# A change to a kernel

A Trainium2 kernel in raw Bass. Each change is traced through the code before it is run; then its result is given, and at the end why.

## The inputs

From the reference program:

~~~python
D_MODEL = 1024
BATCH = 1
SEQ = 1024
DEPTH = 2
A_HEADS = 4
A_HEAD_DIM = 64
A_WIDTH = A_HEADS * 2 * A_HEAD_DIM
Q_BLOCK = 128
B_WIDTH = 512
B_GROUPS = 4
B_GROUP_DIM = B_WIDTH // B_GROUPS
B_CHUNK = 128
C_HEADS = 8
C_HEAD_DIM = 64
C_WIDTH = C_HEADS * C_HEAD_DIM
C_PATTERNS = ((128, 1), (512, 4), (2048, 16))
C_BLOCK = 128
N_BRANCH = 3
BRANCH_WIDTH = 512
IN_COLS = 4 * A_WIDTH + 3 * B_WIDTH + 4 * C_WIDTH + N_BRANCH * D_MODEL
ROPE_THETA = 500000.0
ROPE_FRAC = 4
EPS = 1e-6
N_META = 16
D_MIX = 1024
FOURIER_HEADS = 4
FOURIER_HEAD_DIM = 64
D_FOURIER = FOURIER_HEADS * FOURIER_HEAD_DIM
POOL_WINDOWS = (2, 4, 8, 16)
N_POOL_GROUPS = 4
POOL_GROUP_DIM = 64
D_POOL = N_POOL_GROUPS * POOL_GROUP_DIM
MLA_HEADS = 4
QK_NOPE_DIM = 128
QK_ROPE_DIM = 64
V_HEAD_DIM = 128
D_ATTN = MLA_HEADS * V_HEAD_DIM
Q_LORA_RANK = 384
KV_LORA_RANK = 256
ROPE_THETA_2 = 10000.0
QUERY_BLOCK = 128
NORM_EPS = 1e-6
_drawn_inputs = setup_inputs
def setup_inputs(seed=0):
    out = dict(first_inputs(seed))
    for name, value in second_inputs(seed + 1).items():
        if name != "x":
            out[name + "_2"] = value
    return out
def setup_inputs(seed=0):
    import zlib
    import numpy as np
    out = dict(_drawn_inputs(seed))
    spreads = {}
    factors = {'lam_q1': 2.75,
     'lam_k1': 3.082,
     'lam_q2': 3.207,
     'subln_g': 4.276,
     'sgu_ln_g': 7.336,
     'sgu_ln_b': 8.0,
     'norm_w_2': 4.424,
     'pool_scale_2': 8.0,
     'q_norm_w_2': 8.0,
     'kv_norm_w_2': 8.0,
     'final_norm_w_2': 2.832}
    for name, (base, spread) in spreads.items():
        noise = np.random.default_rng([zlib.crc32(name.encode()), seed]).standard_normal(out[name].shape)
        drawn = base * np.exp(spread * noise) if base else spread * noise
        out[name] = __import__('jax').numpy.asarray(drawn.astype(out[name].dtype))
    for name, factor in factors.items():
        out[name] = (out[name] * factor).astype(out[name].dtype)
    return out
~~~

## The kernel

This version passes the check below. Parts that the changes do not touch are left out, as marked.

~~~python
import math
from contextlib import ExitStack
import numpy as np
import concourse.bass as bass
from concourse import mybir
F32 = mybir.dt.float32
F32R = mybir.dt.float32r
I32 = mybir.dt.int32
ALU = mybir.AluOpType
ACT = mybir.ActivationFunctionType
AX = mybir.AxisListType
P = 128
D = 1024
S = 1024
META = 16
L2 = S + META
DEPTH = 2
# ... lines 18 to 30 left out
COL = {"aq": 0, "ak": 512, "av": 1024, "az": 1536, "bu": 2048, "bv": 2560, "bz": 3072,
# ... lines 32 to 36 left out
TC1 = [(0, 512), (512, 512)]
# ... lines 38 to 44 left out
NR = 3
NS = 2
ENGINES = ("pe", "act", "dve", "pool", "sp")
class Engine:
# ... lines 49 to 51 left out
    def wait(self, *marks):
        for m in marks:
            if isinstance(m, list):
                self.wait(*m)
            elif m is not None:
                self.queue.append((m, None, 0))
        return self
    def do(self, fn, sem=None, step=1):
        sem = sem or self.name
        self.counts[sem] = self.counts.get(sem, 0) + step
        self.queue.append((sem, fn, step))
        return (sem, self.counts[sem])
    def dma(self, sem, out, in_):
        return self.do(lambda e: e.dma_start(out, in_), sem, 16)
    def now(self):
        return (self.name, self.counts[self.name])
    def replay(self, eng, sems):
        waited = {}
        for at, fn, step in self.queue:
# ... lines 71 to 74 left out
            else:
                fn(eng).then_inc(sems[at], step)
class Shared:
    pass
def state(nc, t, order, stop):
    env = Shared()
    env.counts = {}
    env.pe, env.act, env.dve, env.pool, env.sp = (Engine(n, env.counts) for n in ENGINES)
    env.engine = {"dve": env.dve, "pool": env.pool}
    env.nc, env.t, env.order, env.stop = nc, t, order, stop
    env.used = []
    env.loaded = 0
    env.weights_split, env.weights_used, env.stage_split = {}, {}, {}
    env.bank = 0
    env.bank_emptied = [None, None]
    env.pt_emptied = None
# ... lines 91 to 96 stand in the diff
    size = int(np.prod(shape[1:])) * 4
    end = off + (size + 31) // 32 * 32
    assert end <= 229344, (name, end)
    env.offset[name] = end
    return env.nc.alloc_sbuf_tensor_at(name, list(shape), dt, offset=off)
def alloc(env):
# ... lines 103 to 105 left out
    env.h0 = o
    env.H = (at(env, "Hhi", o, [P, 8, S], F32R), at(env, "Hlo", o + 32768, [P, 8, S], F32R))
    env.ob = at(env, "ob", o + 65536, [P, P])
    o += 66560
    env.y0 = o
    env.Y = (at(env, "Yhi", o, [P, 4, L2], F32R), at(env, "Ylo", o + 16640, [P, 4, L2], F32R))
    env.X = at(env, "X", o, [P, 8, L2])
    o += 33280
    env.stage = [at(env, f"stage{i}", o + 4096 * i, [P, 1024]) for i in range(NS)]
    o += 4096 * NS
    env.W = []
# ... lines 117 to 119 left out
    env.ident = at(env, "ident", o, [P, P])
    o += 512
    env.ones = at(env, "ones", o, [P, P])
    o += 512
    env.vec = at(env, "vec", o, [P, 128])
    o += 512
    env.st = at(env, "st", o, [P, 192])
    o += 768
    env.free0 = o
    env.pj = [nc.alloc_psum_tensor(f"pj{i}", (P, 512), F32) for i in range(2)]
    env.pS = nc.alloc_psum_tensor("pS", (P, 2048), F32)
# ... lines 131 to 136 stand in the diff
    src = env.t["wstream"][c, :, 0:n]
    got = env.sp.wait(env.stage_split.get(c - NS)).dma(f"w{s}", stage, src)
    th = env.pool.wait(got, env.weights_used.get(c - NR)).do(lambda e: e.tensor_scalar(hi, stage, 1.0, 0.0, ALU.mult, ALU.add))
    tl = env.pool.wait(th).do(lambda e: e.tensor_tensor(lo, stage, hi.bitcast(F32), ALU.subtract))
    env.stage_split[c] = tl
    env.weights_split[c] = tl
def weights(env, key):
    i = len(env.used)
    env.used.append(key)
    if env.order is not None:
        assert env.order[i] == key
        while env.loaded <= min(i + NR - 1, len(env.order) - 1):
            load(env, env.loaded)
            env.loaded += 1
    return i, env.W[i % NR], env.weights_split.get(i)
def passes(env, ps, w, r, ks, first=True, last=True):
    todo = []
    for wa, ra in ks:
        todo += [(wa(w[0]), ra(r[0])), (wa(w[0]), ra(r[1])), (wa(w[1]), ra(r[0]))]
    def fn(e):
        for i, (a, b) in enumerate(todo):
            m = e.matmul(ps, a, b, start=first and i == 0, stop=last and i == len(todo) - 1)
        return m
    return fn
def unit(env, w, koff, K, r, t0, n, *waits):
    b = env.bank
    env.bank = 1 - b
    ks = [(lambda x, k=k: x[:, koff + k * P:koff + k * P + P], lambda x, k=k: x[:, k, t0:t0 + n])
          for k in range(K)]
    ps = env.pj[b][:, 0:n]
    tok = env.pe.wait(env.bank_emptied[b], *waits).do(passes(env, ps, w, r, ks))
    return b, ps, tok
def chunk(env, key, tcs, evac, koff=0, K=8, r=None, rtok=None):
    box = {}
    def one(i):
        if i == 0:
            box["w"] = weights(env, key)
        ci, w, wt = box["w"]
        t0, n = tcs[i]
        toks = rtok if rtok is not None else env.h_ready
        b, ps, tok = unit(env, w, koff, K, r or env.H, t0, n, wt, toks[i])
        if i == len(tcs) - 1:
            env.weights_used[ci] = tok
        env.bank_emptied[b] = evac(ps, tok, i, t0, n)
    return [lambda i=i: one(i) for i in range(len(tcs))]
def run(env, units):
    for u in units:
        u()
def fill(env, n=1):
    for _ in range(n):
        if env.fillers:
            env.fillers.pop(0)()
def split(env, src, hi, lo, *waits, eng="dve", scale=None):
    th = env.act.wait(*waits).do(lambda e: e.activation(hi, src, ACT.Copy, scale=1.0 if scale is None else scale))
    if scale is None:
        return env.engine[eng].wait(th, *waits).do(lambda e: e.tensor_tensor(lo, src, hi.bitcast(F32), ALU.subtract))
    return env.dve.wait(th, *waits).do(lambda e: e.scalar_tensor_tensor(out=lo, in0=src, scalar=scale, in1=hi.bitcast(F32),
                                                           op0=ALU.mult, op1=ALU.subtract))
def rstd(env, acc, acctok, tiles, count, diag, RS, *waits):
    st = env.st
# ... lines 197 to 200 left out
        for i, (t0, n) in enumerate(tiles):
# ... lines 202 to 204 left out
    parts = [(slice(0, full), slice(0, nfull))]
# ... lines 206 to 210 left out
    env.po_emptied = tv
# ... lines 212 to 215 left out
    for i, (t0, n) in enumerate(tiles):
        td.append(env.dve.wait(tp, *waits).do(lambda e, i=i, n=n: e.tensor_scalar(
            diag[0:n, i, 0:n], env.ident[0:n, 0:n], st[0:n, 16 + i:17 + i], None, ALU.mult)))
    env.diag_built = td[-1]
# ... lines 220 to 223 left out
        ps = env.pj[env.bank]
        bi = env.bank
        env.bank = 1 - bi
# ... lines 227 to 232 left out
        tok = env.pe.wait(td[i:i + len(tl)], env.bank_emptied[bi]).do(bc)
        t0 = tl[0][0]
        n = sum(x for _, x in tl)
        tc = env.act.wait(tok, *waits).do(lambda e, ps=ps, t0=t0, n=n: e.activation(RS[:, t0:t0 + n], ps[:, 0:n], ACT.Copy))
        env.bank_emptied[bi] = tc
# ... lines 238 to 240 left out
def normalise(env, X, x_ready, RS, rtok, tcs, gain, tmps, *waits):
    rel = [None] * len(tmps)
    env.h_ready = []
    n_ = 0
    for t0, n in tcs:
        toks = []
        for k in range(8):
            i = n_ % len(tmps)
            n_ += 1
            tmp = tmps[i][:, 0:n]
# ... lines 251 to 253 left out
            rel[i] = split(env, tmp, env.H[0][:, k, t0:t0 + n], env.H[1][:, k, t0:t0 + n], a, *waits,
# ... lines 255 to 257 left out
def alloc1(env):
    o = env.free0
    env.cos = at(env, "cos", o, [P, S]); o += 4096
    env.sin = at(env, "sin", o, [P, S]); o += 4096
    env.mask = {"a": at(env, "mA", o, [P, S]), "c": at(env, "mC", o + 4096, [P, S])}; o += 8192
    env.s1 = o
    env.qk = {n: (at(env, f"{n}hi", o + 8192 * i, [P, S], F32R), at(env, f"{n}lo", o + 8192 * i + 4096, [P, S], F32R))
               for i, n in enumerate("qk")}
    o += 16384
    env.V = [at(env, f"V{i}", o + 4096 * i, [P, 8, P]) for i in range(2)]; o += 8192
    env.Z = at(env, "Z", o, [P, S]); o += 4096
    env.tmp = [at(env, f"tmp{i}", o + 2048 * i, [P, 512]) for i in range(4)]; o += 8192
    env.Pm = [[at(env, f"P{i}{m}", o + 8192 * i + 4096 * m, [P, S]) for m in range(2)] for i in range(2)]
    o += 16384
    env.PT = [at(env, f"PT{m}", o + 4096 * m, [P, 8, P]) for m in range(2)]; o += 8192
    o = env.s1
    env.U = at(env, "U", o, [P, 4, S]); o += 16384
    env.VT = at(env, "VT", o, [P, 4, S]); o += 16384
    env.bt = [at(env, f"bt{i}", o + 2048 * i, [P, 512]) for i in range(6)]; o += 12288
    env.vb = (at(env, "vbhi", o, [P, 512], F32R), at(env, "vblo", o + 2048, [P, 512], F32R)); o += 4096
    env.wc = (at(env, "wchi", o, [P, 4, P], F32R), at(env, "wclo", o + 2048, [P, 4, P], F32R)); o += 4096
    env.brow = [at(env, f"brow{i}", o + 2048 * i, [P, 512]) for i in range(3)]; o += 6144
    o = env.s1
# ... lines 281 to 287 stand in the diff
    env.acc = at(env, "acc1", o, [P, S]); o += 4096
    env.sq = [at(env, f"sq1{i}", o + 2048 * i, [P, 512]) for i in range(2)]; o += 4096
    o = env.s1
    env.posi = at(env, "posi", o, [P, S], I32)
    env.ang = [at(env, f"ang{i}", o + 4096 * (i + 1), [P, S]) for i in range(5)]
    env.lam = at(env, "lam", o + 24576, [P, DEPTH, 4, 64])
    env.lamt = at(env, "lamt", o + 24576 + 2048, [P, 64])
def phase(env):
    env.ph = [e.now() for e in (env.pe, env.act, env.dve, env.pool) if e.queue]
    return env.ph
def prologue(env):
    t = env.t
    env.diag_built = None
    env.ph = None
    c = [env.sp.dma("c0", env.ident[:, :], t["c_ident"]), env.sp.dma("c0", env.vec[:, :], t["c_vec"])]
    o1 = env.dve.do(lambda e: e.memset(env.ones[:, :], 1.0))
    env.const = [c[-1], o1]
def tables(env):
    t, st, vec = env.t, env.st, env.vec
# ... lines 307 to 310 left out
    x = env.dve.wait(d, env.const).do(lambda e: e.tensor_copy(posf[:, :], env.posi[:, :]))
    x = env.dve.wait(x).do(lambda e: e.tensor_scalar(a[:, :], posf[:, :], vec[:, 16:17], None, ALU.mult))
    out = []
    for quarter, dst in ((0.0, env.sin), (0.25, env.cos)):
        y = env.dve.wait(x, out).do(lambda e, q=quarter: e.tensor_scalar(k[:, :], a[:, :], 1.0 / TWO_PI, q, ALU.mult, ALU.add))
        y = env.dve.wait(y).do(lambda e: e.tensor_scalar(ks[:, :], k[:, :], MAGIC, None, ALU.add))
# ... lines 317 to 347 left out
        lt.append(env.dve.wait(env.const).do(lambda e, l=l: e.tensor_scalar(
            vec[:, 48 + l:49 + l], vec[:, 50 + l:51 + l], 0.5 * (1.0 - LAM_INIT[l]), None, ALU.mult)))
    env.nlam = [st[:, 64 + 4 * l + 3:64 + 4 * l + 4] for l in range(DEPTH)]
    env.tabtok = [tabs, lt]
def loadmasks(env):
    env.masktok = [env.sp.wait(env.ph).dma("c3", env.mask["a"][:, :], env.t["c_masks"][0, :, :]),
                    env.sp.wait(env.ph).dma("c3", env.mask["c"][:, :], env.t["c_masks"][1, :, :])][-1]
def first_x(env):
    d = None
    toks = []
# ... lines 358 to 360 left out
    env.x_ready = toks
def square(env, k, i, t0, n, xo, tok):
    src = env.X[:, k, xo + t0:xo + t0 + n]
    if k == 0:
        env.acctok[i] = env.act.wait(tok, env.ph).do(lambda e: e.activation(env.acc[:, t0:t0 + n], src, ACT.Square))
# ... lines 366 to 368 left out
    a = env.act.wait(tok, env.sq_added[s], env.ph).do(lambda e: e.activation(env.sq[s][:, 0:n], src, ACT.Square))
    env.acctok[i] = env.dve.wait(a, env.acctok[i]).do(lambda e: e.tensor_tensor(
        env.acc[:, t0:t0 + n], env.acc[:, t0:t0 + n], env.sq[s][:, 0:n], ALU.add))
    env.sq_added[s] = env.acctok[i]
def squares(env, toks, xo, tcs):
    env.acctok = {}
    env.sq_added = [None, None]
    env.sqn = 0
    for k in range(8):
        for i, (t0, n) in enumerate(tcs):
            square(env, k, i, t0, n, xo, toks[k])
def norm1(env, l):
    ph = phase(env)
    rt = rstd(env, env.acc, list(env.acctok.values()), [(i * P, P) for i in range(8)], D, env.diag, env.RS, ph)
    normalise(env, env.X, env.x_ready, env.RS, rt, TC1, lambda k: env.vec[:, 32 + 8 * l + k:33 + 8 * l + k],
                   env.ntmp, ph)
    phase(env)
def evac_qk(env, name, scale, rel):
    hi, lo = env.qk[name]
# ... lines 388 to 438 stand in the diff
    key = lambda n, j: ("in1", l, COL[br + n] + j * P)
    def qk_units(j, rel):
# ... lines 441 to 447 stand in the diff
    qktok, l_cols = {}, {}
    stat = lambda s: 96 + 12 * (s % 8)
    def scores(s):
        nonlocal s_read
        j, qb = steps[s]
        nk = (qb + 1) * P
        qhi, khi = env.qk["q"], env.qk["k"]
        toks = []
        for m in range(2):
            r = slice(64 * m, 64 * m + 64)
            def fn(e, r=r, m=m, nk=nk, qb=qb):
                for c0 in range(0, nk, 512):
                    n = min(512, nk - c0)
                    out = env.pS[:, 1024 * m + c0:1024 * m + c0 + n]
                    for i, (a, b) in enumerate(((0, 0), (0, 1), (1, 0))):
                        x = e.matmul(out, qhi[a][r, qb * P:qb * P + P], khi[b][r, c0:c0 + n],
                                     start=i == 0, stop=i == 2)
                return x
            toks.append(env.pe.wait(s_read[m], env.qktok["q"][qb // 4], env.qktok["k"][0], env.qktok["k"][1] if qb >= 4 else None).do(fn))
        qktok[s] = toks
    def soft(s):
        j, qb = steps[s]
# ... lines 470 to 473 left out
        for m in range(2):
            p = env.Pm[s % 2][m][:, 0:nk]
            tt.append(env.dve.wait(qktok[s][m], p_used[s % 2][m], env.masktok, env.ph).do(lambda e, p=p, m=m, b=b, nk=nk, qb=qb: e.tensor_tensor_reduce(
# ... lines 477 to 484 left out
    def combine(s):
        b = stat(s)
        j, qb = steps[s]
        nk = (qb + 1) * P
        r = env.dve.wait(l_cols[s]).do(lambda e: e.reciprocal(st[:, b + 4:b + 6], st[:, b + 2:b + 4]))
        if diff:
            x = env.dve.wait(r, env.tabtok).do(lambda e: e.tensor_scalar(st[:, b + 6:b + 7], st[:, b + 5:b + 6], env.nlam[l],
                                                         st[:, b + 2:b + 3], ALU.mult, ALU.mult))
            p0, p1 = (env.Pm[s % 2][m][:, 0:nk] for m in range(2))
            x = env.dve.wait(x).do(lambda e: e.scalar_tensor_tensor(
                out=p0, in0=p1, scalar=st[:, b + 6:b + 7], in1=p0, op0=ALU.mult, op1=ALU.add))
            p_used[s % 2][1] = x
# ... lines 497 to 596 stand in the diff
    ph = env.ph
    rows = [env.sp.wait(ph).dma("c4", env.brow[i][:, :], t["brows"][l, i:i + 1, :].to_broadcast([P, 512])) for i in range(3)][-1]
    d = env.sp.wait(ph).dma("c5", bt[4][:, :], t["sguT"][l, :, :])
    a = env.pool.wait(d).do(lambda e: e.affine_select(
        out=bt[4][:, :].rearrange("p (g t) -> p g t", g=4), in_=bt[4][:, :].rearrange("p (g t) -> p g t", g=4),
        compare_op=ALU.is_ge, fill=0.0, base=0, pattern=[[0, 4], [1, P]], channel_multiplier=-1))
    weights_split = split(env, bt[4][:, :].rearrange("p (g t) -> p g t", g=4), env.wc[0][:, :, :], env.wc[1][:, :, :], a, ph)
    bt_used = [None] * 6
    gn = [0]
    key = lambda n, j: ("in1", l, COL["b" + n] + j * P)
    vtok = [[None] * 2 for _ in range(4)]
    utok = [[None] * 2 for _ in range(4)]
    def gelu(dst, toks, j):
        def evac(ps, tok, i, t0, n):
# ... lines 611 to 613 left out
            x = env.act.wait(tok, bt_used[2 * g], ph).do(lambda e: e.activation(a[:, :], ps, ACT.Square))
            x = env.dve.wait(x).do(lambda e: e.tensor_scalar(a[:, :], a[:, :], GELU_A, 1.0, ALU.mult, ALU.add))
            x = env.dve.wait(x, bt_used[2 * g + 1], ph).do(lambda e: e.tensor_tensor(b[:, :], a[:, :], ps, ALU.mult))
            bt_used[2 * g] = x
            x = env.act.wait(x).do(lambda e: e.activation(b[:, :], b[:, :], ACT.Tanh, scale=GELU_C))
# ... lines 619 to 623 left out
    def gate(j):
        def evac(ps, tok, i, t0, n):
# ... lines 626 to 642 left out
    mtok = [[], []]
    lrel = [weights_split]
    for n in range(8):
        c = slice(n * P, n * P + P)
        def tr(e, c=c):
            for g in range(4):
                x = e.transpose(pt[:, g * P:g * P + P], env.VT[:, g, c], env.ident[:, :])
            return x
# ... lines 651 to 661 left out
        env.pt_emptied = x
        x = env.pool.wait(x, rows).do(lambda e, w=w: e.tensor_tensor(w[:, :], w[:, :], env.brow[0][:, :], ALU.mult))
        x = env.pool.wait(x).do(lambda e, w=w: e.tensor_tensor(w[:, :], w[:, :], env.brow[1][:, :], ALU.add))
# ... lines 665 to 674 left out
        vb_used = env.pe.wait(x, weights_split, env.po_emptied).do(mix)
# ... lines 676 to 678 left out
        env.po_emptied = x
        mtok[n // 4].append(x)
    fill(env, 99)
    env.ytok = [[], []]
    for i, (t0, n) in enumerate(TC1):
        for j in range(4):
            w = bt[4 + j % 2]
            x = env.dve.wait(mtok[i], utok[j][i], bt_used[4 + j % 2]).do(lambda e, w=w, j=j, t0=t0, n=n: e.scalar_tensor_tensor(
                out=w[:, :], in0=env.VT[:, j, t0:t0 + n], scalar=0.25, in1=env.U[:, j, t0:t0 + n],
                op0=ALU.mult, op1=ALU.mult))
            x = split(env, w[:, :], env.Y[0][:, j, t0:t0 + n], env.Y[1][:, j, t0:t0 + n], x, env.y_free)
            bt_used[4 + j % 2] = x
# ... lines 691 to 743 stand in the diff
    if final:
        env.h_ready = h_ready
def output1(env, l):
    ph = phase(env)
    xo = META if l == DEPTH - 1 else 0
    env.acctok, env.sq_added, env.sqn = {}, [None, None], 0
    ring_added = [[], []]
    env.x_ready = []
    env.restok = []
    src = env.t["xT"] if l == 0 else env.t["xres"]
    for e_ in range(8):
        ring = env.xr[e_ % 2]
        ld = env.sp.wait(ring_added[e_ % 2], env.resready[e_], ph).dma(f"r{e_ % 2}", ring[:, :], src[e_, :, :])
        toks = []
        def evac(ps, tok, i, t0, n, e_=e_, ring=ring, ld=ld, toks=toks):
            x = env.dve.wait(tok, ld, ph).do(lambda e: e.tensor_tensor(env.X[:, e_, xo + t0:xo + t0 + n], ps, ring[:, t0:t0 + n],
                                                         ALU.add))
            square(env, e_, i, t0, n, xo, x)
            toks.append(x)
            return x
# ... lines 764 to 766 left out
        if l + 1 < DEPTH:
            env.restok.append(env.sp.wait(toks).dma(f"t{e_ % 2}", env.t["xres"][e_, :, :], env.X[:, e_, 0:S]))
    env.resready = env.restok
# ... lines 770 to 773 left out
    env.resready = [None] * 8
    env.y_free = None
    for l in range(DEPTH):
        norm1(env, l)
        env.mb_stored = [None, None]
        env.mtok = [None] * 8
        env.y_free = env.ph + list(env.restok) if l else env.ph
# ... lines 781 to 796 left out
    env.H = (at(env, "H2hi", h, [P, 8, L2], F32R), at(env, "H2lo", h + 33280, [P, 8, L2], F32R))
    env.YA = (at(env, "YAhi", h, [P, 4, L2], F32R), at(env, "YAlo", h + 16640, [P, 4, L2], F32R))
    o = h + 33280
    env.qn = (at(env, "qnhi", o, [P, L2], F32R), at(env, "qnlo", o + 4160, [P, L2], F32R)); o += 8320
    env.qr = (at(env, "qrhi", o, [P, L2], F32R), at(env, "qrlo", o + 4160, [P, L2], F32R)); o += 8320
    env.kn = (at(env, "knhi", o, [P, L2], F32R), at(env, "knlo", o + 4160, [P, L2], F32R)); o += 8320
    v0 = at(env, "V20", o, [P, 9, P]); o += 4608
    env.yt2 = at(env, "yt2", o, [P, 352]); o += 1408
    env.rt = [at(env, f"rt{i}", o + 1056 * i, [P, 260]) for i in range(2)]
    o = env.free0
    env.cos2 = at(env, "cos2", o, [P, L2]); o += 4160
    env.sin2 = at(env, "sin2", o, [P, L2]); o += 4160
    env.s2 = o
    env.X2 = at(env, "X2", o, [P, 8, L2]); o += 33280
    env.xr2 = [at(env, f"xr2{i}", o + 4160 * i, [P, L2]) for i in range(2)]; o += 8320
    env.acc2 = at(env, "acc2", o, [P, L2]); o += 4160
    env.sq2 = [at(env, f"sq2{i}", o + 1056 * i, [P, 260]) for i in range(2)]; o += 2112
    env.RS2 = at(env, "RS2", o, [P, L2]); o += 4160
    env.diag2 = at(env, "diag2", o, [P, 9, 116]); o += 4192
# ... lines 816 to 854 left out
def square2(env, X, k, i, t0, n, tok):
    src = X[:, k, t0:t0 + n]
# ... lines 857 to 893 left out
def fourier_pool(env, l):
    t, st, po = env.t, env.st, env.po
# ... lines 896 to 917 left out
    def evac_f(i):
        def evac(ps, tok, c, t0, n):
            x = env.act.wait(tok, ph).do(lambda e: e.activation(env.Fx[i][:, t0:t0 + n], ps, ACT.Copy))
            ftok[i].append(x)
            return x
# ... lines 923 to 927 left out
        def evac(ps, tok, c, t0, n):
            x = env.act.wait(tok, ph).do(lambda e: e.activation(env.PX[i][:, 8 + t0:8 + t0 + n], ps, ACT.Copy))
            ptok[i].append(x)
            return x
# ... lines 932 to 1042 left out
        def evac(ps, tok, c, t0, n):
            g, w, rel = silu2(ps, tok)
            x = env.pool.wait(rel, fytok[i]).do(lambda e: e.tensor_tensor(w[:, :], w[:, :], env.Fy[:, i, t0:t0 + n], ALU.mult))
            gt_used[g] = split(env, w[:, :], env.Y[0][:, i, t0:t0 + n], env.Y[1][:, i, t0:t0 + n], x, env.y_free,
                                  scale=0.5)
            env.y2tok[c].append(gt_used[g])
            return rel
# ... lines 1050 to 1148 left out
        def evac(ps, tok, c, t0, n, j=j):
            w = qt[2 + c]
            x = env.act.wait(tok, rel2[c], ph).do(lambda e: e.activation(w[:, :], ps, ACT.Tanh, scale=0.5))
            y = env.dve.wait(x).do(lambda e: e.scalar_tensor_tensor(out=w[:, :], in0=w[:, :], scalar=1.0, in1=ps,
                                                                op0=ALU.add, op1=ALU.mult))
            rel2[c] = env.sp.wait(y).dma(f"g{c}", env.t["agate"][j, :, t0:t0 + n], w[:, :])
            return y
# ... lines 1156 to 1160 left out
    def evac(ps, tok, c, t0, n):
        for i, j in ((0, 32), (32, 0), (64, 96), (96, 64)):
            x = env.act.wait(tok, relbox[0], env.ph).do(lambda e, i=i, j=j: e.activation(sw[i:i + 32, 0:n], ps[j:j + 32, :], ACT.Copy))
        b = env.dve.wait(tok, x, relbox[1], env.tab2, env.ph).do(lambda e: e.scalar_tensor_tensor(
            out=t1[:, 0:n], in0=ps, scalar=scale, in1=env.cos2[:, t0:t0 + n], op0=ALU.mult, op1=ALU.mult))
        y = env.pool.wait(x, env.tab2).do(lambda e: e.tensor_tensor(sw[:, 0:n], sw[:, 0:n], env.sin2[:, t0:t0 + n], ALU.mult))
        d = env.dve.wait(b, y).do(lambda e: e.scalar_tensor_tensor(
            out=t1[:, 0:n], in0=sw[:, 0:n], scalar=scale, in1=t1[:, 0:n], op0=ALU.mult, op1=ALU.add))
        relbox[0] = d
        relbox[1] = toks[c] = split(env, t1[:, 0:n], parts[0][:, t0:t0 + n], parts[1][:, t0:t0 + n], d, rel())
        return b
    return evac
def attention2(env, l):
# ... lines 1174 to 1188 left out
        def evac(ps, tok, c, t0, n):
            toks[c] = split(env, ps, dst[0][:, t0:t0 + n], dst[1][:, t0:t0 + n], tok, rel, ph, scale=scale)
            return toks[c]
        return evac
    def rope_units(h, rel):
        return chunk(env, ("uq", l, 4 + h // 2), TC2, evac_rope(env, env.qr, -SCALE2, rtok, lambda: [rel, ph],
                                                                    env.rt[0], env.rt[1], rb),
                          K=3, r=env.QN, rtok=env.qntok)
# ... lines 1197 to 1213 left out
            def fn(e):
                for i, (t0, n) in enumerate(tiles):
                    q = 0
                    for k in range(2):
                        for a, b in ((0, 0), (1, 0), (0, 1)):
                            x = e.matmul(ps[0:n, i * P:i * P + P], env.KN[a][:, k, t0:t0 + n],
                                         w[b][:, k * P:k * P + P], start=q == 0, stop=q == 5)
                            q += 1
                return x
# ... lines 1223 to 1248 left out
    def scores(s):
        h, q = steps[s]
        q0, nq = KT[q]
        r = slice(64 * (h % 2), 64 * (h % 2) + 64)
        def fn(e):
            for c, (t0, n) in enumerate(TC2):
                out = env.pS[0:nq, 512 * c:512 * c + n]
                i = 0
                for A, B, rr in ((env.qn, env.kn, slice(0, P)), (env.qr, env.KR, r)):
                    for a, b in ((0, 0), (0, 1), (1, 0)):
                        x = e.matmul(out, A[a][rr, q0:q0 + nq], B[b][rr, t0:t0 + n], start=i == 0, stop=i == 5)
                        i += 1
            return x
        qk[s] = env.pe.wait(env.stage_split2, qtok, ktok, rtok, env.krtok).do(fn)
# ... lines 1263 to 1281 left out
            def tr(e, f=f, tl=tl):
                for i, (t0, n) in enumerate(tl):
                    x = e.transpose(pt[0:n, i * 116:i * 116 + nq], env.P2[s % 2][0:nq, t0:t0 + n],
                                    env.ident[0:nq, 0:nq])
                return x
# ... lines 1287 to 1298 left out
        def pv(e):
            for i, (t0, n) in enumerate(KT):
                x = e.matmul(po[0:nq, 0:P], env.PT2[0:n, i, 0:nq], env.V2[h % 2][0:n, i, :], start=i == 0, stop=i == 8)
            return x
# ... lines 1303 to 1343 left out
def output2(env, l):
# ... lines 1345 to 1351 left out
    for e_ in range(8):
# ... lines 1353 to 1355 left out
        def evac(ps, tok, i, t0, n, e_=e_, ring=ring, ld=ld, toks=toks):
            x = env.dve.wait(tok, ld, ph).do(lambda e: e.tensor_tensor(env.X2[:, e_, t0:t0 + n], ps, ring[:, t0:t0 + n], ALU.add))
            square2(env, env.X2, e_, i, t0, n, x)
            toks.append(x)
            return x
# ... lines 1361 to 1367 left out
def second_block(env):
    env.stage_split2 = None
    X = env.X
    for l in range(DEPTH):
# ... lines 1372 to 1380 left out
        X = env.X2
# ... lines 1382 to 1415 left out
def replay(nc, p):
    with ExitStack() as ctx:
# ... lines 1418 to 1420 left out
        def _(eng):
            p.sp.replay(eng, sems)
        @block.tensor
        def _(eng):
            p.pe.replay(eng, sems)
        @block.vector
        def _(eng):
            p.dve.replay(eng, sems)
        @block.scalar
        def _(eng):
            p.act.replay(eng, sems)
        @block.gpsimd
        def _(eng):
            p.pool.replay(eng, sems)
def constants():
    vec = np.zeros((P, 128), np.float32)
# ... lines 1437 to 1442 left out
    rel = q - (np.arange(S)[None, :] - 896)
# ... lines 1444 to 1513 left out
def layout(a, order):
    c = constants()
    vec = c["c_vec"]
# ... lines 1517 to 1526 left out
    f = {"xT": np.ascontiguousarray(a["x"][0].T).reshape(8, P, S),
         "positions": a["positions"].reshape(1, S),
         "lam": np.stack([a[n] for n in ("lam_q1", "lam_k1", "lam_q2", "lam_k2")], 1).reshape(1, DEPTH * 256),
         "sguT": np.ascontiguousarray(a["sgu_w"].transpose(0, 3, 1, 2)).reshape(DEPTH, P, 512),
         "brows": np.stack([a["sgu_ln_g"], a["sgu_ln_b"], a["sgu_b"].reshape(DEPTH, 512)], 1),
         "metaT": np.ascontiguousarray(a["meta_tokens_2"].T).reshape(8, P, META),
         "fwbd": np.stack([diagonal(a["fourier_w_2"][l]) for l in range(DEPTH)]),
# ... lines 1534 to 1540 stand in the diff
        t[n] = nc.dram_tensor(n, s, F32, kind="ExternalOutput").ap()
    for n, s in SHAPES.items():
        t[n] = nc.dram_tensor(n, s, F32, kind="Internal").ap()
# ... lines 1544 to 1557 left out
~~~

## The check

Each version is built for the chip and then run in the instruction-level simulator with its race detector on. The run must end, and the outputs must be finite and agree with the reference within bounds. A version can fail by a data race, a semaphore race, a deadlock, NaN or inf, wrong values, a read of memory that it has not written, or a refusal by the build. The simulator fills memory that was never written with NaN and refuses most reads of bytes that still belong to an earlier tile.

## Change 1, to the kernel above

~~~diff
--- before.py
+++ after.py
@@ -91,6 +91,7 @@
     env.po_emptied = None
     env.fillers = []
     env.offset = {}
+    env.gate_stored = {}
     alloc(env)
     return env
 def at(env, name, off, shape, dt=F32):
@@ -131,6 +132,7 @@
     env.pt = nc.alloc_psum_tensor("pt", (P, 512), F32)
     env.po = nc.alloc_psum_tensor("po", (P, 512), F32)
 def load(env, c):
+    assert c < NR or c - NR in env.weights_used
     s, r = c % NS, c % NR
     n = width(env.order[c])
     stage, hi, lo = env.stage[s][:, 0:n], env.W[r][0][:, 0:n], env.W[r][1][:, 0:n]
@@ -281,7 +283,7 @@
     env.RS = at(env, "RS1", o, [P, S])
     env.diag = at(env, "diag1", o + 4096, [P, 8, P])
     env.ntmp = [at(env, f"ntmp1{i}", o + 8192 + 2048 * i, [P, 512]) for i in range(4)]
-    env.TH = at(env, "TH", o, [P, 8, S]); o += 32768
+    env.TH = [at(env, f"TH{i}", o + 4096 * i, [P, S]) for i in range(4)]; o += 16384
     env.Mb = [at(env, f"Mb{i}", o + 4096 * i, [P, S]) for i in range(2)]; o += 8192
     env.mt = [at(env, f"mt{i}", o + 2048 * i, [P, 512]) for i in range(2)]; o += 4096
     env.xr = [at(env, f"xr{i}", o + 4096 * i, [P, S]) for i in range(2)]; o += 8192
@@ -388,51 +390,79 @@
     sw, t1 = env.tmp[0], env.tmp[1]
     mask = [(i + 8) % 16 if i < 16 else i for i in range(32)]
     def evac(ps, tok, i, t0, n):
-        a = env.dve.wait(tok, env.tr[0], env.ph).do(lambda e: e.stream_shuffle(sw[:, :], ps, mask))
-        b = env.dve.wait(tok, env.tr[1], env.tabtok, env.ph).do(lambda e: e.scalar_tensor_tensor(
+        a = env.dve.wait(tok, env.tmp_read[0], env.ph).do(lambda e: e.stream_shuffle(sw[:, :], ps, mask))
+        b = env.dve.wait(tok, env.tmp_read[1], env.tabtok, env.ph).do(lambda e: e.scalar_tensor_tensor(
             out=t1[:, :], in0=ps, scalar=scale, in1=env.cos[:, t0:t0 + n], op0=ALU.mult, op1=ALU.mult))
         c = env.pool.wait(a, env.tabtok).do(lambda e: e.tensor_tensor(sw[:, :], sw[:, :], env.sin[:, t0:t0 + n], ALU.mult))
         d = env.dve.wait(b, c).do(lambda e: e.scalar_tensor_tensor(
             out=t1[:, :], in0=sw[:, :], scalar=scale, in1=t1[:, :], op0=ALU.mult, op1=ALU.add))
-        env.tr[0] = d
-        env.tr[1] = env.qktok[name][i] = split(env, t1[:, :], hi[:, t0:t0 + n], lo[:, t0:t0 + n], d, rel(), env.ph)
+        env.tmp_read[0] = d
+        env.tmp_read[1] = env.qktok[name][i] = split(env, t1[:, :], hi[:, t0:t0 + n], lo[:, t0:t0 + n], d, rel(), env.ph)
         return b
     return evac
-def evac_v(env, buf, rel):
-    vt = env.tmp[2]
-    def evac(ps, tok, i, t0, n):
-        a = env.act.wait(tok, env.tr[2], env.ph).do(lambda e: e.activation(vt[:, :], ps, ACT.Copy))
-        def tr(e):
+def value_units(env, key, buf, rel):
+    box = {}
+    toks = env.vtok[buf]
+    def one(i):
+        if i == 0:
+            box["w"] = weights(env, key)
+        ci, w, wt = box["w"]
+        b = env.bank
+        env.bank = 1 - b
+        ps = env.pj[b]
+        def fn(e):
             for c in range(4):
-                m = e.transpose(env.pt[:, c * P:c * P + P], vt[:, c * P:c * P + P], env.ident[:, :])
+                t0 = 512 * i + c * P
+                todo = [(x, y, k) for k in range(8) for x, y in ((0, 0), (1, 0), (0, 1))]
+                for q, (x, y, k) in enumerate(todo):
+                    m = e.matmul(ps[:, c * P:c * P + P], env.H[x][:, k, t0:t0 + P], w[y][:, k * P:k * P + P],
+                                 start=q == 0, stop=q == len(todo) - 1)
             return m
-        b = env.pe.wait(a, env.pt_emptied, env.const).do(tr)
-        env.tr[2] = b
-        env.pt_emptied = env.vtok[buf][i] = env.act.wait(b, rel, env.ph).do(lambda e: e.activation(
-            env.V[buf][:, 4 * i:4 * i + 4, :], env.pt[:, :].rearrange("p (a b) -> p a b", a=4), ACT.Copy))
-        return a
-    return evac
+        tok = env.pe.wait(env.bank_emptied[b], wt, env.h_ready[i]).do(fn)
+        if i == 1:
+            env.weights_used[ci] = tok
+        toks[i] = env.act.wait(tok, rel, env.ph).do(lambda e: e.activation(
+            env.V[buf][:, 4 * i:4 * i + 4, :], ps[:, :].rearrange("p (a b) -> p a b", a=4), ACT.Copy))
+        env.bank_emptied[b] = toks[i]
+    return [lambda i=i: one(i) for i in range(2)]
+def gate_units(env, l, n):
+    th = env.tmp[2]
+    units = []
+    for d in range(8):
+        env.gate_stored[d] = [None, None]
+        def evac(ps, tok, i, t0, w, d=d):
+            a = env.act.wait(tok, env.tmp_read[2], env.ph).do(lambda e: e.activation(th[:, :], ps, ACT.Tanh, scale=0.5))
+            env.tmp_read[2] = env.gate_stored[d][i] = env.sp.wait(a).dma(
+                "gs", env.t["gates"][l, n // 2, d, :, t0:t0 + w], th[:, :])
+            return a
+        units += chunk(env, ("in1", l, COL["gl"] + n * D + d * P), TC1, evac)
+    return units
 def evac_z(env, rel):
     th = env.tmp[2]
     def evac(ps, tok, i, t0, n):
-        a = env.act.wait(tok, env.tr[2], env.ph).do(lambda e: e.activation(th[:, :], ps, ACT.Tanh, scale=0.5))
+        a = env.act.wait(tok, env.tmp_read[2], env.ph).do(lambda e: e.activation(th[:, :], ps, ACT.Tanh, scale=0.5))
         b = env.dve.wait(a, rel, env.ph).do(lambda e: e.scalar_tensor_tensor(
             out=env.Z[:, t0:t0 + n], in0=th[:, :], scalar=1.0, in1=ps, op0=ALU.add, op1=ALU.mult))
-        env.tr[2] = env.ztok[i] = b
+        env.tmp_read[2] = env.ztok[i] = b
         return b
     return evac
 def attention(env, l, br):
     diff = br == "a"
     st, po, pt = env.st, env.po, env.pt
-    env.tr = [None] * 4
+    env.tmp_read = [None] * 4
     env.qktok = {"q": [None] * 2, "k": [None] * 2}
     env.vtok = [[None] * 2 for _ in range(2)]
     env.ztok = [None] * 2
     env.ytok = [[], []]
     qk_used = None
     v_used = [None, None]
-    z_used = None
+    z_used = [None]
     s_read = [None, None]
+    turned = {}
+    def pt_index(s, m):
+        return s % 2 if diff else m
+    def pt_of(s, m):
+        return env.PT[pt_index(s, m)]
     p_used = [[None, None], [None, None]]
     pt_used = [None, None]
     mask = env.mask[br]
@@ -441,7 +471,7 @@
         return (chunk(env, key("q", j), TC1, evac_qk(env, "q", -SCALE1, lambda: rel))
                 + chunk(env, key("k", j), TC1, evac_qk(env, "k", 1.0, lambda: rel)))
     def v_units(j):
-        return chunk(env, key("v", j), TC1, evac_v(env, j % 2, v_used[j % 2]))
+        return value_units(env, key("v", j), j % 2, v_used[j % 2])
     run(env, qk_units(0, None))
     run(env, v_units(0))
     steps = [(j, qb) for j in range(4) for qb in range(8)]
@@ -497,100 +527,122 @@
             return [x]
         return [[l_cols[s][0], r], [l_cols[s][1], r]]
     ready = {}
-    evn = [0]
+    def turns(s):
+        j, qb = steps[s]
+        nb = qb + 1
+        turned[s] = []
+        for m, tok in enumerate(ready[s]):
+            dst = pt_of(s, m)
+            for f in range(0, nb, 4):
+                c = min(4, nb - f)
+                if f == 0:
+                    bank, emptied = pt, env.pt_emptied
+                else:
+                    b = env.bank
+                    env.bank = 1 - b
+                    bank, emptied = env.pj[b], env.bank_emptied[b]
+                def tr(e, m=m, f=f, c=c, bank=bank):
+                    for i in range(c):
+                        x = e.transpose(bank[:, i * P:i * P + P], env.Pm[s % 2][m][:, (f + i) * P:(f + i) * P + P],
+                                        env.ident[:, :])
+                    return x
+                a = env.pe.wait(tok, emptied, env.const).do(tr)
+                src = bank[:, 0:c * P].rearrange("p (a b) -> p a b", a=c)
+                if diff or m == 0:
+                    x = env.act.wait(a, pt_used[pt_index(s, m)], env.ph).do(
+                        lambda e, src=src, f=f, c=c, dst=dst: e.activation(dst[:, f:f + c, :], src, ACT.Copy))
+                else:
+                    x = env.dve.wait(a, pt_used[pt_index(s, m)], env.ph).do(
+                        lambda e, src=src, f=f, c=c, dst=dst: e.tensor_copy(dst[:, f:f + c, :], src))
+                if f == 0:
+                    env.pt_emptied = x
+                else:
+                    env.bank_emptied[b] = x
+                turned[s].append(x)
+            p_used[s % 2][m] = a
     def values(s):
         j, qb = steps[s]
         nb = qb + 1
         v = env.V[j % 2]
-        pvt = None
-        for m, tok in enumerate(ready[s]):
-            ev = []
-            for f in range(0, nb, 4):
-                c = min(4, nb - f)
-                def tr(e, m=m, f=f, c=c):
-                    for i in range(c):
-                        x = e.transpose(pt[:, i * P:i * P + P], env.Pm[s % 2][m][:, (f + i) * P:(f + i) * P + P],
-                                        env.ident[:, :])
-                    return x
-                a = env.pe.wait(tok, env.pt_emptied).do(tr)
-                dst = env.PT[m][:, f:f + c, :]
-                src = pt[:, 0:c * P].rearrange("p (a b) -> p a b", a=c)
-                evn[0] += 1
-                if evn[0] % 2:
-                    x = env.dve.wait(a, pt_used[m], env.ph).do(lambda e, dst=dst, src=src: e.tensor_copy(dst, src))
-                else:
-                    x = env.act.wait(a, pt_used[m], env.ph).do(lambda e, dst=dst, src=src: e.activation(dst, src, ACT.Copy))
-                env.pt_emptied = x
-                ev.append(x)
-            p_used[s % 2][m] = a
-            w = P if diff else 64
-            def pv(e, m=m, w=w):
+        w = P if diff else 64
+        def pv(e):
+            for m in range(1 if diff else 2):
                 for kb in range(nb):
-                    x = e.matmul(po[:, m * w:m * w + w], env.PT[m][:, kb, :], v[:, kb, m * w:m * w + w],
+                    x = e.matmul(po[:, m * w:m * w + w], pt_of(s, m)[:, kb, :], v[:, kb, m * w:m * w + w],
                                  start=kb == 0, stop=kb == nb - 1)
-                return x
-            pvt = env.pe.wait(ev, env.vtok[j % 2][0], env.vtok[j % 2][1] if nb > 4 else None, env.po_emptied if m == 0 else None).do(pv)
-            pt_used[m] = pvt
-        v_used[j % 2] = pvt
-        return pvt
+            return x
+        x = env.pe.wait(turned[s], env.vtok[j % 2][0], env.vtok[j % 2][1] if nb > 4 else None, env.po_emptied).do(pv)
+        for m in range(1 if diff else 2):
+            pt_used[pt_index(s, m)] = x
+        v_used[j % 2] = x
+        return x
     ob_turned = [None]
-    def finish(s, pvt):
-        nonlocal z_used
-        j, qb = steps[s]
+    def normal(s, pvt):
         b = stat(s)
         ob = env.ob
         if diff:
-            x = env.act.wait(pvt, ob_turned[0], env.ph).do(lambda e: e.activation(ob[:, :], po[:, 0:P], ACT.Square, scale=st[:, b + 4:b + 5],
-                                                      accum_out=st[:, b + 7:b + 8]))
+            x = env.act.wait(pvt, ob_turned[0], env.ph).do(lambda e: e.activation(
+                ob[:, :], po[:, 0:P], ACT.Square, scale=st[:, b + 4:b + 5], accum_out=st[:, b + 7:b + 8]))
             x = env.dve.wait(x).do(lambda e: e.tensor_scalar(st[:, b + 8:b + 9], st[:, b + 7:b + 8], 1.0 / P, EPS,
-                                                         ALU.mult, ALU.add))
-            x = env.pool.wait(x, env.const).do(lambda e: e.tensor_tensor(st[:, b + 9:b + 10], st[:, b + 8:b + 9], env.vec[:, 0:1],
-                                                          ALU.pow))
-            x = env.dve.wait(x).do(lambda e: e.tensor_scalar(st[:, b + 10:b + 11], st[:, b + 9:b + 10],
-                                                         st[:, b + 4:b + 5], None, ALU.mult))
-            x = env.act.wait(x).do(lambda e: e.activation(ob[:, :], po[:, 0:P], ACT.Copy, scale=st[:, b + 10:b + 11]))
-        else:
-            for m in range(2):
-                x = env.act.wait(pvt, ready[s][m], ob_turned[0], env.ph).do(lambda e, m=m: e.activation(
-                    ob[:, 64 * m:64 * m + 64], po[:, 64 * m:64 * m + 64], ACT.Copy, scale=st[:, b + 4 + m:b + 5 + m]))
-        x = ob_turned[0] = env.pe.wait(x).do(lambda e: e.transpose(po[:, 256:384], ob[:, :], env.ident[:, :]))
+                                                             ALU.mult, ALU.add))
+            x = env.pool.wait(x, env.const).do(lambda e: e.tensor_tensor(st[:, b + 9:b + 10], st[:, b + 8:b + 9],
+                                                                         env.vec[:, 0:1], ALU.pow))
+            x = env.pool.wait(x).do(lambda e: e.tensor_tensor(st[:, b + 10:b + 11], st[:, b + 9:b + 10],
+                                                              st[:, b + 4:b + 5], ALU.mult))
+            return env.act.wait(x).do(lambda e: e.activation(ob[:, :], po[:, 0:P], ACT.Copy, scale=st[:, b + 10:b + 11]))
+        for m in range(2):
+            x = env.act.wait(pvt, ready[s][m], ob_turned[0], env.ph).do(lambda e, m=m: e.activation(
+                ob[:, 64 * m:64 * m + 64], po[:, 64 * m:64 * m + 64], ACT.Copy, scale=st[:, b + 4 + m:b + 5 + m]))
+        return x
+    def finish(s, normed):
+        j, qb = steps[s]
+        x = ob_turned[0] = env.pe.wait(normed).do(lambda e: e.transpose(po[:, 256:384], env.ob[:, :], env.ident[:, :]))
         yt = env.tmp[3]
         c = (qb % 4) * P
         gain = env.vec[:, 48 + l:49 + l] if diff else 0.5
-        x = env.dve.wait(x, env.ztok[qb // 4], env.tr[3], env.ph).do(lambda e: e.scalar_tensor_tensor(
+        x = env.dve.wait(x, env.ztok[qb // 4], env.tmp_read[3], env.ph).do(lambda e: e.scalar_tensor_tensor(
             out=yt[:, c:c + P], in0=po[:, 256:384], scalar=gain, in1=env.Z[:, qb * P:qb * P + P],
             op0=ALU.mult, op1=ALU.mult))
         env.po_emptied = x
         if qb % 4 == 3:
             h = qb // 4
-            env.tr[3] = split(env, yt[:, :], env.Y[0][:, j, 512 * h:512 * h + 512],
+            env.tmp_read[3] = split(env, yt[:, :], env.Y[0][:, j, 512 * h:512 * h + 512],
                                     env.Y[1][:, j, 512 * h:512 * h + 512], x, env.y_free)
-            env.ytok[h].append(env.tr[3])
+            env.ytok[h].append(env.tmp_read[3])
         if qb == 7:
-            z_used = x
+            z_used[0] = x
     scores(0)
     soft(0)
     ready[0] = combine(0)
+    gates = gate_units(env, l, 0 if diff else 2)
+    normed = None
     for s, (j, qb) in enumerate(steps):
         if qb == 0:
             env.fillers += chunk(env, key("z", j), TC1, evac_z(env, z_used))
             if j < 3:
                 env.fillers += v_units(j + 1)
-        if s + 1 < len(steps):
-            if qb == 7:
-                fill(env, 99)
+            env.fillers += gates[4 * j:4 * j + 4]
+        if qb < 7:
+            scores(s + 1)
+        turns(s)
+        if qb < 7:
+            soft(s + 1)
+        if normed:
+            finish(s - 1, normed)
+        if qb == 6 and j < 3:
+            env.fillers = qk_units(j + 1, qktok[s + 1]) + env.fillers
+            fill(env, 4)
+        fill(env, 1)
+        pvt = values(s)
+        if qb < 7:
+            ready[s + 1] = combine(s + 1)
+        normed = normal(s, pvt)
+        if qb == 7 and s + 1 < len(steps):
             scores(s + 1)
             soft(s + 1)
-            if qb == 6:
-                if j < 3:
-                    env.fillers += qk_units(j + 1, qktok[s + 1])
-        fill(env, 1 if qb < 6 else 2)
-        pvt = values(s)
-        if s + 1 < len(steps):
             ready[s + 1] = combine(s + 1)
-        if qb == 0:
-            fill(env, 1)
-        finish(s, pvt)
+            fill(env, 99)
+    finish(s, normed)
     fill(env, 99)
 def mixing(env, l):
     t, st, bt, po, pt = env.t, env.st, env.bt, env.po, env.pt
@@ -691,53 +743,62 @@
             env.ytok[i].append(x)
 def merge(env, l, n, first, final):
     ph = phase(env)
-    thtok = [[None] * 2 for _ in range(8)]
-    for d in range(8):
-        def evac(ps, tok, i, t0, w, d=d):
-            x = env.act.wait(tok, ph).do(lambda e: e.activation(env.TH[:, d, t0:t0 + w], ps, ACT.Tanh, scale=0.5))
-            thtok[d][i] = x
-            return x
-        run(env, chunk(env, ("in1", l, COL["gl"] + n * D + d * P), TC1, evac))
-    ph2 = phase(env) if final else None
+    th_used = [None] * 4
+    ph2 = ph if final else None
     mb_stored = env.mb_stored
     mt_added = [None, None]
     h_ready = [[], []]
-    for pair in range(4):
-        box = {}
-        for d in (2 * pair, 2 * pair + 1):
-            mb = env.Mb[d % 2]
+    box = {}
+    thtok = {}
+    for d in range(8):
+        TH, mb = env.TH[d % 4], env.Mb[d % 2]
+        if first and d % 2 == 0:
+            for g in (d, d + 1):
+                thtok[g] = [None, None]
+                def evac(ps, tok, i, t0, w, g=g):
+                    thtok[g][i] = env.act.wait(tok, th_used[g % 4], ph).do(
+                        lambda e: e.activation(env.TH[g % 4][:, t0:t0 + w], ps, ACT.Tanh, scale=0.5))
+                    return thtok[g][i]
+                run(env, chunk(env, ("in1", l, COL["gl"] + n * D + g * P), TC1, evac))
+        if not first:
+            ld = env.sp.wait(mb_stored[d % 2], env.mtok[d], ph).dma(f"m{d % 2}", mb[:, :], env.t["merged"][d, :, :])
+            thtok[d] = [env.sp.wait(env.gate_stored[d], th_used[d % 4], ph).dma(
+                f"gl{d % 4}", TH[:, :], env.t["gates"][l, n // 2, d, :, :])] * 2
+        parts = []
+        used = []
+        for i, (t0, w) in enumerate(TC1):
+            if d % 2 == 0 and i == 0:
+                box["w"] = weights(env, ("wb", l, n, d // 2))
+            ci, wt, wtok = box["w"]
+            b, ps, tok = unit(env, wt, 512 * (d % 2), 4, env.Y, t0, w, wtok, env.ytok[i])
+            env.weights_used[ci] = tok
+            if first:
+                x = env.dve.wait(tok, thtok[d][i], mb_stored[d % 2], ph).do(
+                    lambda e, t0=t0, w=w, ps=ps, mb=mb, TH=TH: e.scalar_tensor_tensor(
+                        out=mb[:, t0:t0 + w], in0=TH[:, t0:t0 + w], scalar=1.0, in1=ps, op0=ALU.add, op1=ALU.mult))
+                env.bank_emptied[b] = x
+            else:
+                mt = env.mt[i]
+                x = env.dve.wait(tok, thtok[d][i], mt_added[i], ph).do(
+                    lambda e, t0=t0, w=w, ps=ps, mt=mt, TH=TH: e.scalar_tensor_tensor(
+                        out=mt[:, :], in0=TH[:, t0:t0 + w], scalar=1.0, in1=ps, op0=ALU.add, op1=ALU.mult))
+                env.bank_emptied[b] = x
+                y = env.pool.wait(x, ld).do(lambda e, t0=t0, w=w, mt=mt, mb=mb: e.tensor_tensor(
+                    mb[:, t0:t0 + w], mb[:, t0:t0 + w], mt[:, :], ALU.add))
+                mt_added[i] = y
+            used.append(x)
             if not first:
-                ld = env.sp.wait(mb_stored[d % 2], env.mtok[d], ph).dma(f"m{d % 2}", mb[:, :], env.t["merged"][d, :, :])
-            parts = []
-            for i, (t0, w) in enumerate(TC1):
-                if not box:
-                    box["w"] = weights(env, ("wb", l, n, pair))
-                ci, wt, weights_split = box["w"]
-                b, ps, tok = unit(env, wt, 512 * (d % 2), 4, env.Y, t0, w, weights_split, env.ytok[i])
-                env.weights_used[ci] = tok
-                if first:
-                    x = env.dve.wait(tok, thtok[d][i], mb_stored[d % 2], ph).do(lambda e, d=d, t0=t0, w=w, ps=ps, mb=mb: e.scalar_tensor_tensor(
-                        out=mb[:, t0:t0 + w], in0=env.TH[:, d, t0:t0 + w], scalar=1.0, in1=ps,
-                        op0=ALU.add, op1=ALU.mult))
-                    env.bank_emptied[b] = x
-                else:
-                    mt = env.mt[i]
-                    x = env.dve.wait(tok, thtok[d][i], mt_added[i], ph).do(lambda e, d=d, t0=t0, w=w, ps=ps, mt=mt: e.scalar_tensor_tensor(
-                        out=mt[:, :], in0=env.TH[:, d, t0:t0 + w], scalar=1.0, in1=ps,
-                        op0=ALU.add, op1=ALU.mult))
-                    env.bank_emptied[b] = x
-                    x = env.pool.wait(x, ld).do(lambda e, t0=t0, w=w, mt=mt, mb=mb: e.tensor_tensor(
-                        mb[:, t0:t0 + w], mb[:, t0:t0 + w], mt[:, :], ALU.add))
-                    mt_added[i] = x
-                    if final:
-                        x = split(env, mb[:, t0:t0 + w], env.H[0][:, d, t0:t0 + w], env.H[1][:, d, t0:t0 + w],
-                                       x, ph2, scale=0.5)
-                        h_ready[i].append(x)
-                parts.append(x)
-            if final:
-                mb_stored[d % 2] = parts
-            else:
-                env.mtok[d] = mb_stored[d % 2] = env.sp.wait(parts).dma(f"s{d % 2}", env.t["merged"][d, :, :], mb[:, :])
+                x = y
+                if final:
+                    x = split(env, mb[:, t0:t0 + w], env.H[0][:, d, t0:t0 + w], env.H[1][:, d, t0:t0 + w],
+                              x, ph2, scale=0.5)
+                    h_ready[i].append(x)
+            parts.append(x)
+        th_used[d % 4] = used
+        if final:
+            mb_stored[d % 2] = parts
+        else:
+            env.mtok[d] = mb_stored[d % 2] = env.sp.wait(parts).dma(f"s{d % 2}", env.t["merged"][d, :, :], mb[:, :])
     env.y_free = env.pe.now()
     phase(env)
     env.ph = env.ph + [x for x in mb_stored if x is not None]
@@ -1534,7 +1595,7 @@
          "pwbd": np.stack([diagonal(a["pool_w_2"][l]) for l in range(DEPTH)]),
          "wstream": stream(order, a)}
     return {**f, **c, **constants2()}
-SHAPES = {"merged": (8, P, S), "xres": (8, P, S), "xres2": (8, P, L2), "agate": (4, P, L2)}
+SHAPES = {"merged": (8, P, S), "gates": (DEPTH, 2, 8, P, S), "xres": (8, P, S), "xres2": (8, P, L2), "agate": (4, P, L2)}
 def program(nc, arrays, order, outs, stop=None):
     t = {n: nc.dram_tensor(n, a.shape, mybir.dt.from_np(a.dtype), kind="ExternalInput").ap() for n, a in arrays.items()}
     for n, s in outs.items():
~~~

### Trace

1. Hunks, in order.
   - `state`: new dict `env.gate_stored`.
   - `load`: build assert that `weights_used[c-NR]` exists.
   - `alloc1`: `TH` becomes four [P,1024] tiles, 16384 B in place of 32768; `Mb`, `mt`, `xr`, `acc`, `sq` move down 16384 B.
   - `evac_qk`: `tr` renamed `tmp_read`.
   - `evac_v` replaced by `value_units`, which computes V token-major straight into `pj`.
   - `gate_units`: gate tanh in `tmp[2]`, stored to DRAM `gates` on semaphore `gs`.
   - `evac_z`: rename; `z_used` becomes a list.
   - `attention`: `turns` split from `values`, `normal` split from `finish`, new filler schedule, `PT` indexed by `s%2` for diff, the `pj` banks used for transposes.
   - `merge`: gates loaded by `gl0..3`, or computed when `first`; `ph2 = ph`.
   - `SHAPES`: `gates` (2,2,8,P,S).

2. Assert and filler schedule. `weights(i)` loads up to `i+2`, so `load` needs `weights_used[i-1]`. Could a half-run chunk be at the head when `qk_units` is prepended? For j=0, step 0 queues z (2 units), v (2), `gates[0:4]` (4): 8. Steps qb 0..5 pop one each, 6 in all: z, v and one whole gate chunk. At qb 6 four qk units go in front and `fill(env, 4)` runs exactly those; `fill(env, 1)` runs a gate unit and qb 7 runs its partner. j=1 and 2 repeat this. j=3 has 6 fillers, all popped by qb 5. Chunks never interleave. In `merge`, both gate chunks finish before `wb`, and `weights_used[ci] = tok` is set before the next `weights`. The assert holds in the printed code.

3. Space. From s1: TH ends at 16384, Mb at 24576, mt 28672, xr 36864, acc 40960, sq 45056. Everything shrinks. TH covers RS, diag and ntmp, all finished before the `ph` that TH writes wait on. `acc` now lies over `Pm[0][0]` in attention and part of `bt` in mixing; `square` waits `env.ph`, and norm1 reads it before closing with `phase(env)`. The tables' scratch ends near s1+26880, below acc. No collision.

4. `value_units`. Output block c is `H[x][:, k, t0:t0+P]` transposed times `w[y][:, k*P:k*P+P]`: 128 tokens by 128 columns, t0 = 512i+128c. That lands in `V[:, 4i+c, :]`, as before. Four groups share one bank, each `start=q == 0`. The Trainium skill says a first matmul clears the bank's bits, not its data; each group has ended before the next starts, so sums survive. `weights_used` is set at i==1 and `bank_emptied[b] = toks[i]`. The reuse guard `v_used[(j+1)%2]` is taken at (j,0), after `values` of (j-1,7). Sound.

5. Is `gs` a shared semaphore with two DMAs in flight? Each gate evac waits `tmp_read[2]`, the previous store's token, before writing `th`; its store waits that `a`. A z evac between waits the store, then leaves DVE token `b`. So one store is in flight at a time. The next attention resets `tmp_read`, but the merge between made SP wait `env.gate_stored[d]` for all d, and DVE consumed those loads; the next `ph` covers that. This closes both the semaphore question and the read of `tmp[2]` by the last store.

6. `turns`. First trip s=0: nb=1, `pt`, wait `pt_emptied`. s=7: f=0 in `pt`, f=4 in `pj[b]`, wait `bank_emptied[b]`, then `bank_emptied[b] = x`. For diff, s writes `PT[s%2]` and waits `pt_used[s%2]` set by `values(s-2)`; for c, `PT[m]` waits `values(s-1)`. `values` waits all of `turned[s]`. `soft(s+1)` waits `p_used[(s+1)%2]`, written by `turns(s-1)`; combine covers the second diff map. Matmuls complete in order, so the last `a` covers earlier groups.

7. `po` and `ob` under the new delay. `finish(s-1)` is emitted before `values(s)`. Its transpose waits `normed`, so Act's reads of `po[:, 0:P]` are done; its DVE read becomes `po_emptied`, which `values(s)` waits on. `normal(s)` waits `ob_turned[0]` from that transpose. No two engines meet in `po`. The stat columns repeat every 8 steps, beyond the one-step delay. The Pool multiply into `b+10` has its wait on the Pool pow, and [P,1] SBUF operands are legal there.

8. Z. At (j,0) `finish` of (j-1,7) runs before the fill, sets `z_used[0]`, and the list is read when the filler executes. `finish` of (j,0) runs at (j,1), after z unit 0; (j,4) needs unit 1, run at (j,1). Right values and order.

9. qk reuse. At qb 6 `scores(s+1)`, which is (j,7), has been emitted; `qk_units(j+1, qktok[s+1])` waits on it. Scores of (j+1,0) come at the end of (j,7), after the qk fill. All waits name already emitted instructions, so the queues, SP included, have no cycle.

10. `merge`. First trips: g=0,1 fill TH0, TH1; d=0,1 consume; g=4 reuses TH0 with `th_used[0]` holding both DVE tokens. Non-first: load d waits both store halves and `th_used[d % 4]`, so each `gl` has one load in flight. `used` holds the DVE reader, not the later Pool token. H is overwritten only in final, where all gate matmuls precede `ph`; removing the second phase is therefore covered.

11. Which branch is `first`? The index `n // 2` maps 0 and 2 to slots 0 and 1; n=1 would read branch 0's gates if it were not first. The calling lines are left out. `merge` must follow its own branch since `Y` and `ytok` are single, but the printed text does not show which comes first. If n=1 is first, it computes its gates inline and every load matches its store. Other unseen users of `TH` or `env.tr` cannot be judged either.

12. Weighing. No printed line gives an unordered access, a cycle or a wrong operand. The riskiest new access is the gate round trip through `tmp[2]` and DRAM, closed by `tmp_read[2] = env.gate_stored[d][i]` and SP's wait on `env.gate_stored[d]`. The remaining risk is the unseen branch order, which would give wrong values. The forecast is a pass.

Verdict before the run: it passes the check (chance of passing: 83 in 100).

### Result

The version read memory that it had not written, or went out of bounds.

~~~text
RuntimeError: Attempt to read data for sbuf tensor H2hi_130 (id: 87) accessed memory that's potentially conflicting with
  - Hhi_49 (line 102, 
~~~

## Trying a fix

The message, cut after "line 102, ", refuses a read through `H2hi_130` because its bytes still belong to `Hhi_49`. `at` places `Hhi` in `alloc`; the second block's allocation rebinds `env.H` to `H2hi` and `H2lo`. The change's `value_units` names `env.H[x]` inside `fn`, which `do` only queues. `replay` calls it after the program is emitted, likely including that rebinding, so first-block V matmuls read `H2hi` with row pitch L2 where `normalise` wrote `Hhi` with pitch S. `unit` never met this: it passes `env.H` as an argument and `passes` slices it while emitting. The repair must keep the first block's pair. Binding it when `value_units` is called does so; renaming the second pair would touch more code. Other attributes read late in the changed code have no printed rebinding.

~~~diff
--- before.py
+++ after.py
@@ -403,4 +403,5 @@
 def value_units(env, key, buf, rel):
     box = {}
+    H = env.H
     toks = env.vtok[buf]
     def one(i):
@@ -416,5 +417,5 @@
                 todo = [(x, y, k) for k in range(8) for x, y in ((0, 0), (1, 0), (0, 1))]
                 for q, (x, y, k) in enumerate(todo):
-                    m = e.matmul(ps[:, c * P:c * P + P], env.H[x][:, k, t0:t0 + P], w[y][:, k * P:k * P + P],
+                    m = e.matmul(ps[:, c * P:c * P + P], H[x][:, k, t0:t0 + P], w[y][:, k * P:k * P + P],
                                  start=q == 0, stop=q == len(todo) - 1)
             return m
~~~

`attention` calls `value_units` while `env.H` is still the first pair, so the queued matmuls now read `Hhi` and `Hlo`, which `env.h_ready[i]` orders after their writes. No instruction, wait, semaphore count or byte of space changes. The run stopped inside the first block, so a later fault may still be hidden: the unseen branch order behind `n // 2`, or the gate round trip through DRAM. The printed waits cover the latter, so a pass is likely. Chance of passing: 88 in 100.

The patched version passed the check.

The pass confirms that the late lookup of `env.H` was the fault and that the check finds no second one behind it; the patched version was not run on a chip. The lines that call `replay` and the second block's allocation are left out; that the closures run after the rebinding rests on the message, which names `H2hi_130` in a read of bytes of `Hhi_49`, and on this pass. The patch cures the fault and adds no wait, gives up no overlap and keeps the whole change. The cause says of `unit` that "it passes `env.H` as an argument"; in fact `chunk` passes `r or env.H` to `unit`. No other printed place needs mending.

## Why change 1 failed

The deciding rule is late binding, and it comes from the code: a name inside a queued closure, unless it is bound as a default argument, takes the value that it has at replay, not the value at the time of `do`. Before the change, `chunk` evaluated `r or env.H` while tracing, and `passes` built its `todo` slices outside `fn`.

A chip would be harmed too: rows of H2 are L2 = 1040 elements wide against 1024, and H2lo starts at h + 33280 against 32768 after `h0`, so, with `h` taken to be `h0` (its line is left out), every H operand except those of `H2hi` at k = 0 addresses wrong elements and V is wrong (not run).

The trace in hindsight. Step 4 went wrong. It quoted `H[x][:, k, t0:t0+P]`, dropping the `env.`, and checked layout, flags and waits, assuming that `env.H` inside `fn` meant the first block's tiles. When the name is evaluated was never asked. Step 8 touched late evaluation for `z_used`, but a filler runs during tracing and `fn` runs at replay.

The printed code shows what to check: `self.queue.append((sem, fn, step))`, the call in `replay`, and the rebinding to `"H2hi"`.

Step 12 repeated the error of step 4: its "No printed line gives an unordered access, a cycle or a wrong operand" is false, and the branch order was not the only remaining risk. Step 11's question about branch order was settled well enough by the pass of the patched version, which leaves `merge` unchanged.

To carry over. When a change moves operand construction into a closure that is replayed after tracing, check each name inside it, `env.` attributes included, for a later rebinding. Where there is one, require the handle to be bound by the time the instruction is recorded.
